# Conditioned transformer layer with two gated FFNs, delta-rule heads and pooling

A Trainium2 kernel in Tile, and a series of changes to it. Each change is traced through the code, then its result is given.

The kernel computes nine modulation vectors from `c` (seven of them while FFN1 runs) and runs FFN1, a mixer of four gated delta-rule heads and four pooling groups, FFN2 and a final norm over 1024 tokens in two halves of 512. Large products use a high and a low float32r part per operand: ScalarE writes the high part, VectorE the remainder, and `mm3` adds three TensorE products in one PSUM bank. At start-up `ada_quarter` yields two columns of `mod[0]`, `mod[1]` and `acol[0]` at a time, so that `modulate` and `first_mm` can begin FFN1 before all columns exist. PSUM is shared by tags `mm` (2), `aux` (3), `rec` (1) and `po` (2), which use all eight banks that the Trainium skill's page "PSUM — Partial Sum Buffer" counts; each `hpool` tag has one slot. The framework orders all accesses from the tiles' reads and writes, and a slot passes to its next tile once every access to the old one is done.

## The inputs

The reference program's inputs, by name, type and shape:

~~~text
x: float32 [1, 1024, 1024]
c: float32 [1, 1024]
w_ada: float32 [1, 1024, 9216]
b_ada: float32 [1, 9216]
norm_ffn1: float32 [1, 1024]
ffn1_gate: float32 [1, 1024, 2816]
ffn1_up: float32 [1, 1024, 2816]
ffn1_down: float32 [1, 2816, 1024]
norm_mix: float32 [1, 1024]
w_in: float32 [1, 1024, 2568]
conv_w: float32 [1, 4, 1536]
a_log: float32 [1, 4]
dt_bias: float32 [1, 4]
gdn_norm: float32 [1, 128]
pool_w: float32 [1, 4, 128, 128]
pool_scale: float32 [1, 512]
w_out: float32 [1, 1024, 1024]
norm_ffn2: float32 [1, 1024]
ffn2_gate: float32 [1, 1024, 2816]
ffn2_up: float32 [1, 1024, 2816]
ffn2_down: float32 [1, 2816, 1024]
final_norm: float32 [1024]
~~~

## The kernel

This version passes the check below.

~~~python
from contextlib import ExitStack
import concourse.bass as bass
import concourse.tile as tile
from concourse import mybir
from concourse._compat import with_exitstack
from concourse.masks import make_identity
F32 = mybir.dt.float32
F32R = mybir.dt.float32r
AF = mybir.ActivationFunctionType
ALU = mybir.AluOpType
AX = mybir.AxisListType
P = 128
D = 1024
T = 1024
HT = 512
KT = D // P
DFF = 2816
NH = 4
NBH = 4
EPS = 1e-6
GROUPS = [(0, 4), (4, 4), (8, 4), (12, 4), (16, 3), (19, 3)]
WINDOWS = (2, 4, 8, 16)
@with_exitstack
def hybrid_layer_kernel(
    ctx: ExitStack,
    tc: tile.TileContext,
    x, c, w_ada, b_ada, norm_ffn1, ffn1_gate, ffn1_up, ffn1_down, norm_mix, w_in, conv_w,
    a_log, dt_bias, gdn_norm, pool_w, pool_scale, w_out, norm_ffn2, ffn2_gate, ffn2_up,
    ffn2_down, final_norm, out,
):
    nc = tc.nc
    V, S, G, PE = nc.vector, nc.scalar, nc.gpsimd, nc.tensor
    uid = [0]
    def nm(s):
        uid[0] += 1
        return f"{s}_{uid[0]}"
    const = ctx.enter_context(tc.tile_pool(name="const", bufs=1))
    apool = ctx.enter_context(tc.tile_pool(name="apool", bufs=1))
    hpool = ctx.enter_context(tc.tile_pool(name="hpool", bufs=1))
    gpool = ctx.enter_context(tc.tile_pool(name="gpool", bufs=1))
    rawp = ctx.enter_context(tc.tile_pool(name="rawp", bufs=4))
    splitp = ctx.enter_context(tc.tile_pool(name="splitp", bufs=6))
    work = ctx.enter_context(tc.tile_pool(name="work", bufs=2))
    small = ctx.enter_context(tc.tile_pool(name="small", bufs=4))
    psum = ctx.enter_context(tc.tile_pool(name="psum", bufs=2, space=bass.MemoryType.PSUM))
    dram = ctx.enter_context(tc.tile_pool(name="dram", bufs=1, space=bass.MemoryType.DRAM))
    def bank(tag="mm"):
        bufs = {"mm": 2, "aux": 3, "rec": 1, "po": 2}[tag]
        return psum.tile([P, HT], F32, tag=tag, bufs=bufs, name=nm(tag))
    def pm():
        return work.tile([P, HT], F32, tag="pm", bufs=4, name=nm("pm"))
    def cvt(n=HT):
        return work.tile([P, n], F32, tag="cv", bufs=4, padded_shape=[P, 528], name=nm("cv"))
    def gtile(i, dt=F32):
        return gpool.tile([P, HT], dt, tag=f"G{i}", name=nm(f"G{i}"))
    def atile(i):
        return apool.tile([P, HT], F32, tag=f"A{i}", name=nm(f"A{i}"))
    def htile(k, h):
        return hpool.tile([P, 2, HT], F32R, tag=f"H{k}_{h}", name=nm(f"H{k}_{h}"))
    def cst(shape, name):
        return const.tile(shape, F32, tag=name, name=name)
    ident = cst([P, P], "ident")
    make_identity(nc, ident)
    ones = cst([P, P], "ones")
    G.memset(ones, 1.0)
    mgt = cst([P, P], "mgt")
    G.affine_select(out=mgt, in_=ones, pattern=[[-1, P]], compare_op=ALU.is_gt, fill=0.0, base=0, channel_multiplier=1)
    mle = cst([P, P], "mle")
    G.affine_select(out=mle, in_=ones, pattern=[[1, P]], compare_op=ALU.is_ge, fill=0.0, base=0, channel_multiplier=-1)
    LEVELS = [16, 32, 64]
    lmask = cst([P, 3, P], "lmask")
    V.memset(lmask, 0.0)
    for i, s in enumerate(LEVELS):
        nb = P // (2 * s)
        v = lmask[:, i].rearrange("p (b two s) -> p b two s", two=2, s=s)[:, :, 0, :]
        o = ones.rearrange("p (b two s) -> p b two s", two=2, s=s)[:, :, 0, :]
        G.affine_select(out=v, in_=o, pattern=[[-2 * s, nb], [0, s]], compare_op=ALU.is_ge, fill=0.0, base=-s, channel_multiplier=1)
        G.affine_select(out=v, in_=v, pattern=[[2 * s, nb], [0, s]], compare_op=ALU.is_ge, fill=0.0, base=2 * s - 1, channel_multiplier=-1)
    ratio = cst([P, 4, 16], "ratio")
    V.memset(ratio, 1.0)
    for g, w in enumerate(WINDOWS):
        for t in range(w - 1):
            V.memset(ratio[:, g, t : t + 1], float(w) / (t + 1))
    epsc = cst([P, 1], "epsc")
    V.memset(epsc, EPS)
    neghalf = cst([P, 8], "neghalf")
    V.memset(neghalf, -0.5)
    crow = gtile(0)[0:8, 0:P]
    nc.sync.dma_start(out=crow, in_=c.rearrange("a (k p) -> (a k) p", p=P))
    xs = {}
    xv = x.rearrange("a (n p) d -> p (a n) d", p=P)
    A = {}
    def load_x(h):
        for n in range(4):
            if h == 0:
                t = hpool.tile([P, D], F32, tag=f"H{n}_1", name=nm("x"))
                nc.sync.dma_start(out=t, in_=xv[:, n])
                xs[h, n] = (t[:, 0:HT], t[:, HT:D])
            else:
                t = (gtile(8 + 2 * n), gtile(9 + 2 * n))
                for b in range(2):
                    nc.sync.dma_start(out=t[b], in_=xv[:, 4 + n, b * HT : (b + 1) * HT])
                xs[h, n] = t
    load_x(0)
    rows = gtile(2)[:, 0:P]
    rows2 = gtile(3)[0:48, 0:P]
    for lo, hi, v in ((0, 72, b_ada), (72, 80, norm_ffn1), (80, 88, norm_mix), (88, 96, norm_ffn2), (96, 100, pool_scale)):
        nc.gpsimd.dma_start(out=rows[lo:hi], in_=v.rearrange("a (k p) -> (a k) p", p=P))
    nc.gpsimd.dma_start(out=rows[100:101], in_=gdn_norm)
    nc.gpsimd.dma_start(out=rows2, in_=conv_w.rearrange("a j (k p) -> (a j k) p", p=P))
    cols = cst([P, 101], "cols")
    ccols = cst([P, 48], "ccols")
    cs = cst([P, 8], "cs")
    ps = bank("po")
    PE.transpose(ps[:, 0:8], crow, ident[0:8, 0:8])
    S.activation(cs, ps[:, 0:8], AF.Silu)
    ps = bank("po")
    PE.transpose(ps[:, 0:101], rows[0:101, :], ident[0:101, 0:101])
    PE.transpose(ps[:, 128:176], rows2, ident[0:48, 0:48])
    V.tensor_copy(cols, ps[:, 0:101])
    V.tensor_copy(ccols, ps[:, 128:176])
    def transpose_x(h):
        ss = small.tile([P, 2, 4], F32, tag="xss", bufs=2, name=nm("xss"))
        for n in range(4):
            for b in range(2):
                junk = cvt()
                if h == 0:
                    V.tensor_tensor_reduce(out=junk, in0=xs[h, n][b], in1=xs[h, n][b], scale=1.0, scalar=0.0, op0=ALU.mult, op1=ALU.add, accum_out=ss[:, b, n : n + 1])
                else:
                    S.activation(junk, xs[h, n][b], AF.Square, accum_out=ss[:, b, n : n + 1])
        rx = small.tile([P, 4], F32, tag="rx", bufs=2, name=nm("rx"))
        V.tensor_tensor(rx, ss[:, 0], ss[:, 1], op=ALU.add)
        S.activation(rx, rx, AF.Sqrt, bias=epsc, scale=1.0 / D)
        V.reciprocal(rx, rx)
        diag = cvt()
        for n in range(4):
            V.tensor_scalar(diag[:, n * P : (n + 1) * P], ident, rx[:, n : n + 1], None, op0=ALU.mult)
        for d in range(KT):
            ps = bank("aux")
            for n in range(4):
                PE.transpose(ps[:, n * P : (n + 1) * P], xs[h, n][d // 4][:, (d % 4) * P : (d % 4 + 1) * P], ident)
            A[d, h] = atile(d + 8 * h)
            S.copy(A[d, h], ps)
        ps = bank("aux")
        PE.matmul(ps, lhsT=ones, rhs=diag, start=True, stop=True)
        R = work.tile([P, HT], F32, tag="U", bufs=4, name=nm("R"))
        S.copy(R, ps)
        return R
    mod = [cst([P, 8], f"mod{j}") for j in range(9)]
    acol = [cst([P, 8], f"acol{i}") for i in range(3)]
    wav = w_ada.rearrange("a (k p) m -> p (a k) m", p=P)
    def ada_quarter(q):
        acc = work.tile([P, 2, 256], F32, tag="U", bufs=4, name=nm("ada"))
        tiles = []
        for i in range(4):
            t = hpool.tile([P, 2, 2, 256], F32, tag=f"H{4 + i}_0", name=nm("adah"))
            for k in range(2):
                nc.sync.dma_start(out=t[:, k], in_=w_ada.rearrange("a (k p) (j m) -> p (a k) j m", p=P, m=D)[:, 2 * i + k, 0:2, q * 256 : (q + 1) * 256])
            tiles.append(t)
        for k in range(KT):
            raw = tiles[k // 2][:, k % 2]
            if k == 0:
                V.tensor_scalar(acc, raw, cs[:, 0:1], None, op0=ALU.mult)
            else:
                V.scalar_tensor_tensor(acc, raw, cs[:, k : k + 1], acc, op0=ALU.mult, op1=ALU.add)
        ps = bank("aux")
        for j in range(2):
            for i in range(2):
                PE.transpose(ps[:, (2 * j + i) * P : (2 * j + i + 1) * P], acc[:, j, i * P : (i + 1) * P], ident)
        red = small.tile([P, 4], F32, tag="red", name=nm("red"))
        V.tensor_reduce(red, ps.rearrange("p (m k) -> p m k", k=P), axis=AX.X, op=ALU.add)
        for j in range(2):
            sl = slice(q * 2, q * 2 + 2)
            V.tensor_tensor(mod[j][:, sl], red[:, 2 * j : 2 * j + 2], cols[:, j * 8 + q * 2 : j * 8 + q * 2 + 2], op=ALU.add)
        V.scalar_tensor_tensor(acol[0][:, sl], mod[1][:, sl], 1.0, cols[:, 72 + q * 2 : 74 + q * 2], op0=ALU.add, op1=ALU.mult)
    def ada_chunk(j, ch):
        m0 = j * D + ch * 512
        acc = work.tile([P, HT], F32, tag="U", bufs=4, name=nm("ada"))
        for k in range(KT):
            raw = rawp.tile([P, HT], F32, tag="raw", name=nm("adaw"))
            nc.sync.dma_start(out=raw, in_=wav[:, k, m0 : m0 + 512])
            if k == 0:
                V.tensor_scalar(acc, raw, cs[:, 0:1], None, op0=ALU.mult)
            else:
                V.scalar_tensor_tensor(acc, raw, cs[:, k : k + 1], acc, op0=ALU.mult, op1=ALU.add)
        ps = bank("aux")
        for i in range(4):
            PE.transpose(ps[:, i * P : (i + 1) * P], acc[:, i * P : (i + 1) * P], ident)
        red = small.tile([P, 4], F32, tag="red", name=nm("red"))
        V.tensor_reduce(red, ps.rearrange("p (m k) -> p m k", k=P), axis=AX.X, op=ALU.add)
        V.tensor_tensor(mod[j][:, ch * 4 : ch * 4 + 4], red, cols[:, j * 8 + ch * 4 : j * 8 + ch * 4 + 4], op=ALU.add)
    fg = [cst([P, 8], f"fg{i}") for i in range(2)]
    def make_acol(i, ch):
        sl = slice(ch * 4, ch * 4 + 4)
        V.scalar_tensor_tensor(acol[i][:, sl], mod[3 * i + 1][:, sl], 1.0, cols[:, 72 + 8 * i + ch * 4 : 76 + 8 * i + ch * 4], op0=ALU.add, op1=ALU.mult)
    def wunit(src):
        n = src.shape[1]
        raw = rawp.tile([P, 4, P], F32, tag="raw", name=nm("raw"))
        nc.sync.dma_start(out=raw[:, :n], in_=src)
        ws = splitp.tile([P, 2, 4, P], F32R, tag="split", name=nm("split"))
        S.copy(ws[:, 0, :n], raw[:, :n])
        V.tensor_tensor(ws[:, 1, :n], raw[:, :n], ws[:, 0, :n].bitcast(F32), op=ALU.subtract)
        return ws
    def wcol(w, j, off=0):
        v = w.rearrange("a (k p) f -> p (a k) f", p=P)
        return [wunit(v[:, 4 * u : 4 * u + 4, off + j * P : off + (j + 1) * P]) for u in range(2)]
    def mm3(ps, ws, j, mv, first, last):
        PE.matmul(ps, lhsT=ws[:, 0, j], rhs=mv[0], start=first, stop=False)
        PE.matmul(ps, lhsT=ws[:, 0, j], rhs=mv[1], start=False, stop=False)
        PE.matmul(ps, lhsT=ws[:, 1, j], rhs=mv[0], start=False, stop=last)
    def hi_lo(dst, src):
        S.copy(dst[0], src)
        V.tensor_tensor(dst[1], src, dst[0].bitcast(F32), op=ALU.subtract)
    H = {}
    def norm_scale(acc):
        ps = bank("aux")
        PE.matmul(ps, lhsT=ones, rhs=acc, start=True, stop=True)
        R = work.tile([P, HT], F32, tag="U", bufs=4, name=nm("R"))
        S.activation(R, ps, AF.Sqrt, bias=epsc, scale=1.0 / D)
        V.reciprocal(R, R)
        return R
    def modulate(h, R, i, src, ks=range(KT)):
        for k in ks:
            xn = pm()
            a, b = acol[i][:, k : k + 1], mod[3 * i][:, k : k + 1]
            V.scalar_tensor_tensor(xn, src[k, h], a, R, op0=ALU.mult, op1=ALU.mult)
            ht = htile(k, h)
            H[k, h] = ht
            S.activation(ht[:, 0], xn, AF.Identity, bias=b)
            V.scalar_tensor_tensor(ht[:, 1], xn, b, ht[:, 0].bitcast(F32), op0=ALU.add, op1=ALU.subtract)
    def sq_add(acc, src, first):
        if first:
            S.activation(acc, src, AF.Square)
        else:
            sq = cvt()
            S.activation(sq, src, AF.Square)
            G.tensor_tensor(acc, acc, sq, op=ALU.add)
    def new_acc():
        return work.tile([P, HT], F32, tag="U", bufs=4, name=nm("acc"))
    def proj(ps, units, h):
        for k in range(KT):
            mm3(ps, units[k // 4], k % 4, (H[k, h][:, 0], H[k, h][:, 1]), k == 0, k == KT - 1)
    def ffn(wg, wu, wd, gate, hooks, after_half, kt_outer=False):
        wdv = wd.rearrange("a (f p) d -> p (a f) d", p=P)
        def silu(ps):
            s = cvt()
            S.activation(s, ps, AF.Silu)
            return s
        def glu(i, h, ps, s):
            g32 = pm()
            V.tensor_tensor(g32, ps, s, op=ALU.mult)
            gts[i, h] = (gtile(4 * i + 2 * h, F32R), gtile(4 * i + 2 * h + 1, F32R))
            hi_lo(gts[i, h], g32)
        for gi, (f0, nf) in enumerate(GROUPS):
            gts = {}
            i0 = 0
            if gi == 0 and kt_outer:
                for f in range(2):
                    for h in range(2):
                        glu(f, h, pss[f, 1, h], silu(pss[f, 0, h]))
                i0 = 2
            elif gi == 0:
                ug, uu, ug1 = wcol(wg, f0), wcol(wu, f0), wcol(wg, f0 + 1)
                s = {}
                for h in range(2):
                    for i, u in ((0, ug), (None, uu), (1, ug1)):
                        ps = bank()
                        proj(ps, u, h)
                        if i is None:
                            glu(0, h, ps, s[0, h])
                        else:
                            s[i, h] = silu(ps)
                uu1 = wcol(wu, f0 + 1)
                for h in range(2):
                    ps = bank()
                    proj(ps, uu1, h)
                    glu(1, h, ps, s[1, h])
                i0 = 2
            for i in range(i0, nf):
                for hk in hooks.get(f0 + i, ()):
                    hk()
                ug, uu = wcol(wg, f0 + i), wcol(wu, f0 + i)
                s = []
                for h in range(2):
                    ps = bank()
                    proj(ps, ug, h)
                    s.append(silu(ps))
                for h in range(2):
                    ps = bank()
                    proj(ps, uu, h)
                    glu(i, h, ps, s[h])
            last = gi == len(GROUPS) - 1
            def down(u, d, h):
                ps = bank()
                for i in range(nf):
                    mm3(ps, u, i, gts[i, h], i == 0, i == nf - 1)
                V.scalar_tensor_tensor(A[d, h], ps, gate[:, d : d + 1], A[d, h], op0=ALU.mult, op1=ALU.add)
            if not last:
                for d in range(KT):
                    u = wunit(wdv[:, f0 : f0 + nf, d * P : (d + 1) * P])
                    for h in range(2):
                        down(u, d, h)
            else:
                for h in range(2):
                    st = after_half[0](h)
                    for d in range(KT):
                        u = wunit(wdv[:, f0 : f0 + nf, d * P : (d + 1) * P])
                        down(u, d, h)
                        after_half[1](h, d, st)
                    after_half[2](h, st)
    def make_fg(i, j):
        V.tensor_scalar(fg[i], mod[j], 0.5, None, op0=ALU.mult)
    def w0_units(u):
        return [[wunit(w.rearrange("a (k p) f -> p (a k) f", p=P)[:, 4 * u : 4 * u + 4, f * P : (f + 1) * P]) for w in (ffn1_gate, ffn1_up)] for f in range(2)]
    def first_mm(h, ks):
        for k in ks:
            for f in range(2):
                for m in range(2):
                    mm3(pss[f, m, h], w0[f][m], k % 4, (H[k, h][:, 0], H[k, h][:, 1]), k == 0, k == KT - 1)
    pss = {(f, m, 0): bank("po" if f else "mm") for f in range(2) for m in range(2)}
    R0 = transpose_x(0)
    ada_quarter(0)
    w0 = w0_units(0)
    modulate(0, R0, 0, A, range(0, 2))
    first_mm(0, range(0, 2))
    ada_quarter(1)
    modulate(0, R0, 0, A, range(2, 4))
    load_x(1)
    first_mm(0, range(2, 4))
    R1 = transpose_x(1)
    modulate(1, R1, 0, A, range(0, 4))
    ada_quarter(2)
    ada_quarter(3)
    for f in range(2):
        for m in range(2):
            pss[f, m, 1] = bank("rec" if f + m == 2 else "aux")
    first_mm(1, range(0, 4))
    w0 = w0_units(1)
    modulate(0, R0, 0, A, range(4, 8))
    first_mm(0, range(4, 8))
    modulate(1, R1, 0, A, range(4, 8))
    first_mm(1, range(4, 8))
    hooks1 = {}
    seq = [(j, ch) for j in (2, 4, 3, 5, 7, 6, 8) for ch in range(2)]
    for i, (j, ch) in enumerate(seq):
        hooks1[2 + i] = [lambda j=j, ch=ch: ada_chunk(j, ch)]
    hooks1[3].append(lambda: make_fg(0, 2))
    hooks1[8] += [lambda: make_acol(1, 0), lambda: make_acol(1, 1)]
    hooks1[14] += [lambda: make_acol(2, 0), lambda: make_acol(2, 1)]
    hooks1[15].append(lambda: make_fg(1, 8))
    park = {}
    def mid1(h, d, acc):
        sq_add(acc, A[d, h], d == 0)
        park[d, h] = dram.tile([P, HT], F32, tag=f"park{d}_{h}", name=nm("park"))
        G.dma_start(out=park[d, h], in_=A[d, h])
    def end1(i):
        def f(h, acc):
            modulate(h, norm_scale(acc), i, A)
        return f
    ffn(
        ffn1_gate, ffn1_up, ffn1_down, fg[0],
        hooks1,
        (lambda h: new_acc(), mid1, end1(1)), kt_outer=True,
    )
    wba = cst([P, KT, 8], "wba")
    nc.sync.dma_start(out=wba, in_=w_in.rearrange("a (k p) f -> p (a k) f", p=P)[:, :, 2048:2056])
    wbs = const.tile([P, KT, 16], F32R, tag="wbs", name="wbs")
    S.copy(wbs[:, :, 0:8], wba)
    V.tensor_tensor(wbs[:, :, 8:16], wba, wbs[:, :, 0:8].bitcast(F32), op=ALU.subtract)
    dtb = cst([P, 4], "dtb")
    nc.sync.dma_start(out=dtb, in_=dt_bias.partition_broadcast(P).rearrange("p a h -> p (a h)"))
    alg = cst([P, 4], "alg")
    nc.sync.dma_start(out=alg, in_=a_log.partition_broadcast(P).rearrange("p a h -> p (a h)"))
    pw = cst([P, 4, P], "pw")
    nc.sync.dma_start(out=pw, in_=pool_w.rearrange("a g i o -> i (a g) o"))
    bas = {}
    def proj_ba(h):
        ps = bank()
        for k in range(KT):
            PE.matmul(ps[0:16], lhsT=wbs[:, k], rhs=H[k, h][:, 0], start=(k == 0), stop=False)
            PE.matmul(ps[0:16], lhsT=wbs[:, k], rhs=H[k, h][:, 1], start=False, stop=(k == KT - 1))
        bas[h] = gtile(14 + h)
        S.copy(bas[h][0:16], ps[0:16])
    beta = cst([P, NH, 8], "beta")
    gg = cst([P, NH, 8], "gg")
    ex = cst([P, 3, NH, 8], "ex")
    def gates():
        ps = bank("aux")
        for n in range(8):
            PE.transpose(ps[:, n * 16 : n * 16 + 16], bas[n // 4][0:16, (n % 4) * P : (n % 4 + 1) * P], ident[0:16, 0:16])
        gt = pm()
        off = [192]
        sb = gt[:, 0:128].rearrange("p (n j) -> p n j", j=16)
        V.tensor_copy(sb, ps[:, 0:128].rearrange("p (n j) -> p n j", j=16))
        bt = gt[:, 128:192].rearrange("p (n j) -> p n j", j=8)
        V.tensor_tensor(bt, sb[:, :, 0:8], sb[:, :, 8:16], op=ALU.add)
        bv = bt[:, :, 0:4].rearrange("p n h -> p h n")
        av = bt[:, :, 4:8].rearrange("p n h -> p h n")
        def t32():
            off[0] += 32
            return gt[:, off[0] - 32 : off[0]].rearrange("p (h n) -> p h n", n=8)
        e = t32()
        S.activation(beta, bv, AF.Sigmoid)
        xx = t32()
        V.tensor_tensor(xx, av, dtb.unsqueeze(2).broadcast_to([P, NH, 8]), op=ALU.add)
        ax = t32()
        V.scalar_tensor_tensor(ax, xx, -1.0, xx, op0=ALU.mult, op1=ALU.max)
        nea = gt[:, 400:404]
        S.activation(e, ax, AF.Exp, scale=-1.0)
        S.activation(nea, alg, AF.Exp)
        s1, s2, pl = t32(), t32(), t32()
        V.tensor_scalar(s2, e, 2.0, None, op0=ALU.add)
        V.reciprocal(s2, s2)
        V.tensor_tensor(s1, e, s2, op=ALU.mult)
        V.tensor_tensor(s2, s1, s1, op=ALU.mult)
        V.tensor_scalar(pl, s2, 2.0 / 17, None, op0=ALU.mult)
        for kk in (15, 13, 11, 9, 7, 5, 3):
            V.scalar_tensor_tensor(pl, pl, 2.0 / kk, s2, op0=ALU.add, op1=ALU.mult)
        V.scalar_tensor_tensor(pl, pl, 2.0, s1, op0=ALU.add, op1=ALU.mult)
        V.tensor_scalar(xx, xx, 0.0, None, op0=ALU.max)
        V.tensor_tensor(xx, xx, pl, op=ALU.add)
        V.tensor_scalar(nea, nea, -1.0, None, op0=ALU.mult)
        V.tensor_tensor(gg, xx, nea.unsqueeze(2).broadcast_to([P, NH, 8]), op=ALU.mult)
        ps = bank("aux")
        gv = gg.rearrange("p h n -> p (h n)")
        for i, m in enumerate((mle, mgt, ones)):
            PE.matmul(ps[:, i * 32 : i * 32 + 32], lhsT=m, rhs=gv, start=True, stop=True)
        S.activation(ex.rearrange("p i h n -> p (i h n)"), ps[:, 0:96], AF.Exp)
    qk = {}
    carry = cst([P, 12, 3], "carry")
    pcarry = cst([P, 4, 16], "pcarry")
    def conv_tile(ps, ct, h, dst):
        cv = cvt(528)
        if h == 0:
            V.memset(cv[:, 13:16], 0.0)
            S.copy(carry[:, ct], ps[:, 509:512])
        else:
            S.copy(cv[:, 13:16], carry[:, ct])
        S.copy(cv[:, 16:528], ps)
        acc = cvt()
        V.tensor_scalar(acc, cv[:, 16:528], ccols[:, 36 + ct : 37 + ct], None, op0=ALU.mult)
        for j in range(3):
            V.scalar_tensor_tensor(acc, cv[:, 13 + j : 525 + j], ccols[:, j * 12 + ct : j * 12 + ct + 1], acc, op0=ALU.mult, op1=ALU.add)
        S.activation(dst, acc, AF.Silu)
    def qkv_dst(hd, which, h):
        if which < 2:
            t = atile(4 * (hd % 3) + 2 * which + h)
        else:
            t = gtile(12 + h)
        qk[hd, which, h] = t
        return t
    def proj_qkv(hd, first=False):
        order = [0, 1, 2]
        if first:
            us = [wcol(w_in, 4 * w + hd) for w in order]
            for h in range(2):
                for w in order:
                    ps = bank()
                    proj(ps, us[w], h)
                    conv_tile(ps, 4 * w + hd, h, qkv_dst(hd, w, h))
                proj_ba(h)
        else:
            for w in order:
                u = wcol(w_in, 4 * w + hd)
                for h in range(2):
                    ps = bank()
                    proj(ps, u, h)
                    conv_tile(ps, 4 * w + hd, h, qkv_dst(hd, w, h))
    zs = {}
    def proj_z(hd):
        u = wcol(w_in, 12 + hd)
        for h in range(2):
            ps = bank()
            proj(ps, u, h)
            zs[hd, h] = work.tile([P, HT], F32, tag="zs", bufs=4, name=nm("zs"))
            S.activation(zs[hd, h], ps, AF.Silu)
    mix = {}
    b4 = [P, NBH, P]
    def v4(t):
        return t.rearrange("p (n j) -> p n j", n=NBH)
    def bc_cols(cl):
        return cl.unsqueeze(2).broadcast_to(b4)
    def bc_mask(m):
        return m.unsqueeze(1).broadcast_to(b4)
    def blk(t, n):
        return t[:, n * P : (n + 1) * P]
    def sm(shape, tag, bufs=3):
        return work.tile(shape, F32, tag=tag, bufs=bufs, name=nm(tag))
    def full(t):
        return t.rearrange("(n x) -> n x", x=16512)[:, 0:16384].rearrange("n (p c) -> p n c", c=P)
    def diag_blocks(t):
        return t.rearrange("(m y) -> m y", y=2064)[:, 0:2048].rearrange("m (r c) -> m r c", c=P)[:, :, 0:16]
    ones16 = ones[0:64, 0:16].unsqueeze(1).broadcast_to([64, 16, 16])
    XD = {}
    zt = cvt()
    V.memset(zt, 0.0)
    for par in range(2):
        for h in range(2):
            XD[par, h] = dram.tile([4 * 16512], F32, tag=f"xd{par}{h}", name=f"xd{par}{h}")
            G.dma_start(out=full(XD[par, h]), in_=v4(zt))
    def gdn_base(hd, sts):
        ub, xb, tb = (pm()[0:64, 0:256].rearrange("p (r c) -> p r c", c=16) for _ in range(3))
        for h in range(2):
            ud = dram.tile([4 * 16512], F32, tag=f"ud{h}", bufs=2, name=nm("ud"))
            nc.sync.dma_start(out=full(ud), in_=v4(sts[h]["U"]))
            dv = diag_blocks(ud)
            nc.sync.dma_start(out=ub[32 * h : 32 * h + 32], in_=dv)
        G.affine_select(out=xb, in_=ones16, pattern=[[1, 16], [-1, 16]], compare_op=ALU.is_equal, fill=0.0, base=0, channel_multiplier=0)
        for j in range(15, 0, -1):
            shp = [64, j, 16 - j]
            t = tb[:, 0:j, j:16]
            V.tensor_tensor(t, ub[:, 0:j, j : j + 1].broadcast_to(shp), xb[:, j : j + 1, j:16].broadcast_to(shp), op=ALU.mult)
            V.tensor_tensor(xb[:, 0:j, j:16], xb[:, 0:j, j:16], t, op=ALU.subtract)
        for h in range(2):
            dv = diag_blocks(XD[hd % 2, h])
            nc.sync.dma_start(out=dv, in_=xb[32 * h : 32 * h + 32])
            X = gset(hd, 2, h)
            nc.sync.dma_start(out=v4(X), in_=full(XD[hd % 2, h]))
            sts[h]["X"] = X
    def gdn_levels(hd, h, st):
        U, X = st["U"], st["X"]
        for i in range(4, 7):
            XT = pm()
            if i < 6:
                V.transpose(XT, X)
            else:
                ps = bank("aux")
                for n in range(4):
                    PE.transpose(blk(ps, n), blk(X, n), ident)
                S.copy(XT, ps)
            ps = bank("aux")
            for n in range(4):
                PE.matmul(blk(ps, n), lhsT=blk(U, n), rhs=blk(XT, n), start=True, stop=True)
            W = pm()
            V.tensor_tensor(v4(W), v4(ps), bc_mask(lmask[:, i - 4]), op=ALU.mult)
            psx = bank("aux")
            for n in range(4):
                PE.matmul(blk(psx, n), lhsT=blk(W, n), rhs=blk(X, n), start=True, stop=True)
            V.tensor_tensor(X, X, psx, op=ALU.subtract)
    def gdn_pre(hd, h):
        q, k, v = (qk[hd, w, h] for w in range(3))
        ns = slice(4 * h, 4 * h + 4)
        st = {}
        rhs = pm()
        G.tensor_tensor(v4(rhs), bc_mask(mle), bc_cols(gg[:, hd, ns]), op=ALU.mult)
        ps = bank("aux")
        PE.matmul(ps, lhsT=mgt, rhs=rhs, start=True, stop=True)
        dec = pm()
        S.activation(dec, ps, AF.Exp)
        G.affine_select(out=v4(dec), in_=v4(dec), pattern=[[0, NBH], [1, P]], compare_op=ALU.is_ge, fill=0.0, base=0, channel_multiplier=-1)
        ss = sm([P, 8], "ss", 4)
        junk = sm([P, P], "junk", 1)
        ktok = gset(hd, 0, h)
        ps = bank("aux")
        for n in range(4):
            PE.transpose(blk(ps, n), blk(k, n), ident)
        S.copy(ktok, ps)
        for n in range(4):
            S.activation(junk, blk(ktok, n), AF.Square, accum_out=ss[:, n : n + 1])
        ps = bank("aux")
        for n in range(4):
            PE.transpose(blk(ps, n), blk(q, n), ident)
        for n in range(4):
            S.activation(junk, blk(ps, n), AF.Square, accum_out=ss[:, 4 + n : 5 + n])
        V.tensor_scalar(ss, ss, EPS, None, op0=ALU.add)
        r = sm([P, 8], "r", 4)
        G.tensor_tensor(r, ss, neghalf, op=ALU.pow)
        sq = sm([P, 4], "sq", 4)
        V.tensor_tensor(sq, ss[:, 0:4], r[:, 0:4], op=ALU.mult)
        w = sm([P, 4], "w", 4)
        V.tensor_tensor(w, r[:, 0:4], r[:, 0:4], op=ALU.mult)
        V.tensor_tensor(w, w, beta[:, hd, ns], op=ALU.mult)
        nw = sm([P, 4], "nw", 4)
        V.tensor_scalar(nw, w, -1.0, None, op0=ALU.mult)
        nwe = sm([P, 4], "nwe", 4)
        V.tensor_tensor(nwe, nw, ex[:, 1, hd, ns], op=ALU.mult)
        rq2 = sm([P, 4], "rq2", 4)
        rq = sm([P, 4], "rq", 4)
        V.tensor_scalar(rq, r[:, 4:8], P ** -0.5, None, op0=ALU.mult)
        V.tensor_tensor(rq2, rq, rq, op=ALU.mult)
        vp = gset(hd, 1, h)
        ps = bank("aux")
        for n in range(4):
            PE.transpose(blk(ps, n), blk(v, n), ident)
        V.tensor_tensor(v4(vp), v4(ps), bc_cols(sq), op=ALU.mult)
        psk = bank("aux")
        for n in range(4):
            PE.matmul(blk(psk, n), lhsT=blk(k, n), rhs=blk(k, n), start=True, stop=True)
        dw = pm()
        V.tensor_tensor(v4(dw), v4(dec), bc_cols(w), op=ALU.mult)
        U = sm([P, HT], "U", 4)
        V.tensor_tensor(U, psk, dw, op=ALU.mult)
        psq = bank("aux")
        for n in range(4):
            PE.matmul(blk(psq, n), lhsT=blk(k, n), rhs=blk(q, n), start=True, stop=True)
        pt = gset(hd, 3, h)
        V.tensor_tensor(pt, psq, dec, op=ALU.mult)
        st.update(q=q, k=k, ktok=ktok, vp=vp, pt=pt, U=U, nw=nw, nwe=nwe, rq=rq, rq2=rq2)
        return st
    def gset(hd, i, h):
        j = 2 * i + h
        if hd % 2 == 0:
            return atile(12 + j) if j < 4 else gtile(j - 4)
        return gtile(4 + j)
    state = {}
    def gdn_rec(hd, h, st):
        if h == 0:
            s0 = sm([P, P], "S", 2)
            V.memset(s0, 0.0)
            state[hd] = s0
        po1, po2 = bank("po"), bank("po")
        ns = slice(4 * h, 4 * h + 4)
        for n in range(4):
            g = 4 * h + n
            s0 = state[hd]
            ps = bank("rec")
            PE.matmul(blk(ps, 0), lhsT=blk(st["k"], n), rhs=s0, start=True, stop=True)
            R = sm([P, P], "Rr", 2)
            V.scalar_tensor_tensor(R, blk(ps, 0), ex[:, 0, hd, g : g + 1], blk(st["vp"], n), op0=ALU.mult, op1=ALU.subtract)
            PE.matmul(blk(po1, n), lhsT=blk(st["q"], n), rhs=s0, start=True, stop=True)
            PE.matmul(blk(ps, 1), lhsT=blk(st["X"], n), rhs=R, start=True, stop=True)
            v3 = sm([P, P], "v3", 2)
            V.tensor_scalar(v3, blk(ps, 1), st["nwe"][:, n : n + 1], None, op0=ALU.mult)
            v2 = sm([P, P], "v2", 2)
            S.mul(v2, blk(ps, 1), st["nw"][:, n : n + 1])
            PE.matmul(blk(ps, 2), lhsT=blk(st["ktok"], n), rhs=v3, start=True, stop=True)
            s1 = sm([P, P], "S", 2)
            V.scalar_tensor_tensor(s1, s0, ex[:, 2, hd, g : g + 1], blk(ps, 2), op0=ALU.mult, op1=ALU.add)
            PE.matmul(blk(po2, n), lhsT=blk(st["pt"], n), rhs=v2, start=True, stop=True)
            state[hd] = s1
        o = st["vp"]
        V.tensor_tensor(v4(o), v4(po1), bc_cols(ex[:, 0, hd, ns]), op=ALU.mult)
        V.tensor_tensor(o, o, po2, op=ALU.add)
        oss = sm([P, 4], "oss", 2)
        junk = sm([P, P], "junk", 1)
        for n in range(4):
            S.activation(junk, blk(o, n), AF.Square, accum_out=oss[:, n : n + 1])
        sc = sm([P, 4], "sc", 2)
        V.scalar_tensor_tensor(sc, oss, 1.0 / P, st["rq2"], op0=ALU.mult, op1=ALU.mult)
        V.tensor_scalar(sc, sc, EPS, None, op0=ALU.add)
        G.tensor_tensor(sc, sc, neghalf[:, 0:4], op=ALU.pow)
        V.tensor_tensor(sc, sc, st["rq"], op=ALU.mult)
        V.tensor_tensor(v4(o), v4(o), bc_cols(sc), op=ALU.mult)
        ps = po1
        for n in range(4):
            PE.transpose(blk(ps, n), blk(o, n), ident)
        mix[hd, h] = gtile(14 + h) if hd == 0 else atile(2 + 2 * hd + h)
        V.scalar_tensor_tensor(mix[hd, h], ps, cols[:, 100:101], zs[hd, h], op0=ALU.mult, op1=ALU.mult)
    def gdn_head(hd):
        sts = [gdn_pre(hd, h) for h in range(2)]
        gdn_base(hd, sts)
        return sts
    def gdn_tail(hd, sts):
        for h in range(2):
            gdn_levels(hd, h, sts[h])
        proj_z(hd)
        for h in range(2):
            gdn_rec(hd, h, sts[h])
    def pool_groups():
        pend = []
        def finish():
            g, h, po = pend.pop()
            ps = bank()
            PE.matmul(ps, lhsT=pw[:, g], rhs=po, start=True, stop=True)
            mix[4 + g, h] = gtile(h) if g == 3 else atile(10 + 2 * g + h)
            S.mul(mix[4 + g, h], ps, cols[:, 96 + g : 97 + g])
        for g in range(4):
            w = WINDOWS[g]
            u = wcol(w_in, 16 + g, 8)
            for h in range(2):
                ps = bank()
                proj(ps, u, h)
                p = cvt(528)
                if h == 0:
                    V.memset(p[:, 0:16], 0.0)
                    S.copy(pcarry[:, g], ps[:, 496:512])
                else:
                    S.copy(p[:, 0:16], pcarry[:, g])
                S.copy(p[:, 16:528], ps)
                if pend:
                    finish()
                ab = [cvt(528), cvt(528)]
                cur, sh, lo = p, 1, 0
                for lev in range(g + 1):
                    nxt = ab[lev % 2]
                    lo += sh
                    G.tensor_tensor(nxt[:, lo:528], cur[:, lo:528], cur[:, lo - sh : 528 - sh], op=ALU.add)
                    cur = nxt
                    sh *= 2
                if h == 0:
                    V.tensor_tensor(cur[:, 16:32], cur[:, 16:32], ratio[:, g], op=ALU.mult)
                po = ab[(g + 1) % 2][:, 16:528]
                V.scalar_tensor_tensor(po, cur[:, 16:528], 1.0 / w, p[:, 16:528], op0=ALU.mult, op1=ALU.subtract)
                pend.append((g, h, po))
        finish()
    proj_qkv(0, first=True)
    gates()
    gs = {0: gdn_head(0)}
    proj_qkv(1)
    for hd in range(NH):
        if hd + 1 < NH:
            gs[hd + 1] = gdn_head(hd + 1)
        gdn_tail(hd, gs[hd])
        if hd + 2 < NH:
            proj_qkv(hd + 2)
    pool_groups()
    mixs = {}
    def mix_split(k, h):
        t = htile(k, h)
        hi_lo((t[:, 0], t[:, 1]), mix[k, h])
        mixs[k, h] = (t[:, 0], t[:, 1])
    for h in range(2):
        for k in (4, 5, 6, 7, 0, 1, 2):
            mix_split(k, h)
    acc = new_acc()
    tmp = {}
    wov = w_out.rearrange("a (k p) f -> p (a k) f", p=P)
    for d in range(KT):
        tmp[d] = gtile((2, 3, 12, 13, 0, 1, 14, 15)[d])
        G.dma_start(out=tmp[d], in_=park[d, 0])
    for d in range(KT):
        u = wcol(w_out, d)
        ps = bank()
        order = [4, 5, 6, 7, 0, 1, 2]
        for i, k in enumerate(order):
            mm3(ps, u[k // 4], k % 4, mixs[k, 0], i == 0, i == len(order) - 1)
        V.scalar_tensor_tensor(tmp[d], ps, mod[5][:, d : d + 1], tmp[d], op0=ALU.mult, op1=ALU.add)
    mix_split(3, 0)
    for d in range(KT):
        u = wunit(wov[:, 3:4, d * P : (d + 1) * P])
        ps = bank()
        mm3(ps, u, 0, mixs[3, 0], True, True)
        A[d, 0] = atile((4, 5, 6, 7, 12, 13, 14, 15)[d])
        V.scalar_tensor_tensor(A[d, 0], ps, mod[5][:, d : d + 1], tmp[d], op0=ALU.mult, op1=ALU.add)
        sq_add(acc, A[d, 0], d == 0)
    mix_split(3, 1)
    modulate(0, norm_scale(acc), 2, A)
    acc = new_acc()
    for d in range(KT):
        A[d, 1] = atile((0, 1, 2, 3, 10, 11, 8, 9)[d])
        G.dma_start(out=A[d, 1], in_=park[d, 1])
    for d in range(KT):
        u = wcol(w_out, d)
        ps = bank()
        for k in range(KT):
            mm3(ps, u[k // 4], k % 4, mixs[k, 1], k == 0, k == KT - 1)
        V.scalar_tensor_tensor(A[d, 1], ps, mod[5][:, d : d + 1], A[d, 1], op0=ALU.mult, op1=ALU.add)
        sq_add(acc, A[d, 1], d == 0)
    modulate(1, norm_scale(acc), 2, A)
    fn = []
    for b in range(2):
        fn.append(work.tile([P, HT], F32, tag="zs", bufs=4, name=nm("fn")))
        nc.sync.dma_start(out=fn[b], in_=final_norm[b * HT : (b + 1) * HT].partition_broadcast(P))
    outv = out.rearrange("a (n p) d -> p (a n) d", p=P)
    def final(h, st):
        for n in range(4):
            pss = [bank("po"), bank("po")]
            ssq = sm([P, 2], "fss", 2)
            junk = cvt()
            for b in range(2):
                for i in range(4):
                    PE.transpose(blk(pss[b], i), blk(A[4 * b + i, h], n), ident)
                S.activation(junk, pss[b], AF.Square, accum_out=ssq[:, b : b + 1])
            r = sm([P, 1], "fr", 2)
            V.tensor_tensor(r, ssq[:, 0:1], ssq[:, 1:2], op=ALU.add)
            S.activation(r, r, AF.Sqrt, bias=epsc, scale=1.0 / D)
            V.reciprocal(r, r)
            for b in range(2):
                o = pm()
                V.scalar_tensor_tensor(o, pss[b], r, fn[b], op0=ALU.mult, op1=ALU.mult)
                G.dma_start(out=outv[:, 4 * h + n, b * HT : (b + 1) * HT], in_=o)
    ffn(ffn2_gate, ffn2_up, ffn2_down, fg[1], {}, (lambda h: None, lambda h, d, st: None, final))
_INS = ['x', 'c', 'w_ada', 'b_ada', 'norm_ffn1', 'ffn1_gate', 'ffn1_up', 'ffn1_down', 'norm_mix', 'w_in', 'conv_w',
        'a_log', 'dt_bias', 'gdn_norm', 'pool_w', 'pool_scale', 'w_out', 'norm_ffn2', 'ffn2_gate', 'ffn2_up',
        'ffn2_down', 'final_norm']
def kernel(**inputs):
    import numpy as _np
    import concourse.bacc as _bacc
    from concourse.bass_utils import run_bass_kernel_spmd as _run
    nc = _bacc.Bacc("TRN2", target_bir_lowering=False, num_devices=1)
    arrays, args = {}, []
    for name in _INS:
        a = _np.ascontiguousarray(inputs[name])
        arrays[f"in_{name}"] = a
        args.append(nc.dram_tensor(f"in_{name}", a.shape, mybir.dt.from_np(a.dtype), kind="ExternalInput").ap())
    args.append(nc.dram_tensor("out_0", (1, T, D), F32, kind="ExternalOutput").ap())
    with tile.TileContext(nc) as tc:
        hybrid_layer_kernel(tc, *args)
    r = _run(nc, [arrays], core_ids=[0])
    return r.results[0]["out_0"]
~~~

## The check

Each version is built for the chip and then run in the instruction-level simulator with its race detector on. The run must end, and the outputs must be finite and agree with the reference within bounds. A version can fail by a data race (a PSUM bank conflict among them), a semaphore race, a deadlock, NaN or inf, wrong values, a read of memory that it has not written, or a refusal by the build. The simulator fills memory that was never written with NaN and refuses most reads of bytes that still belong to an earlier tile. Tile gives a tile its slot at its first write; tiles of one tag take their slots in the order in which the code first writes them, while other ready work may be reordered; a deadlock over slots is found when the kernel is built.

## Change 1, to the kernel above

~~~diff
--- before.py
+++ after.py
@@ -29,7 +29,17 @@
     ffn2_down, final_norm, out,
 ):
     nc = tc.nc
-    V, S, G, PE = nc.vector, nc.scalar, nc.gpsimd, nc.tensor
+    pinned = set()
+    class Pin:
+        def __init__(self, engine, key):
+            self.engine, self.key = engine, key
+        def __getattr__(self, name):
+            f = getattr(self.engine, name)
+            def g(*args, **kwargs):
+                ins = f(*args, **kwargs)
+                return tc.keep_in_program_order(ins) if self.key in pinned else ins
+            return g
+    V, S, G, PE = Pin(nc.vector, "V"), Pin(nc.scalar, "S"), nc.gpsimd, Pin(nc.tensor, "PE")
     uid = [0]
     def nm(s):
         uid[0] += 1
@@ -153,7 +163,7 @@
         acc = work.tile([P, 2, 256], F32, tag="U", bufs=4, name=nm("ada"))
         tiles = []
         for i in range(4):
-            t = hpool.tile([P, 2, 2, 256], F32, tag=f"H{4 + i}_0", name=nm("adah"))
+            t = hpool.tile([P, 2, 2, 256], F32, tag=f"H{4 + i}_{q // 3}", name=nm("adah"))
             for k in range(2):
                 nc.sync.dma_start(out=t[:, k], in_=w_ada.rearrange("a (k p) (j m) -> p (a k) j m", p=P, m=D)[:, 2 * i + k, 0:2, q * 256 : (q + 1) * 256])
             tiles.append(t)
@@ -220,6 +230,10 @@
         V.reciprocal(R, R)
         return R
     def modulate(h, R, i, src, ks=range(KT)):
+        pend = []
+        def low():
+            xn, b, ht = pend.pop(0)
+            V.scalar_tensor_tensor(ht[:, 1], xn, b, ht[:, 0].bitcast(F32), op0=ALU.add, op1=ALU.subtract)
         for k in ks:
             xn = pm()
             a, b = acol[i][:, k : k + 1], mod[3 * i][:, k : k + 1]
@@ -227,7 +241,11 @@
             ht = htile(k, h)
             H[k, h] = ht
             S.activation(ht[:, 0], xn, AF.Identity, bias=b)
-            V.scalar_tensor_tensor(ht[:, 1], xn, b, ht[:, 0].bitcast(F32), op0=ALU.add, op1=ALU.subtract)
+            pend.append((xn, b, ht))
+            if len(pend) > 2:
+                low()
+        while pend:
+            low()
     def sq_add(acc, src, first):
         if first:
             S.activation(acc, src, AF.Square)
@@ -255,9 +273,15 @@
             gts = {}
             i0 = 0
             if gi == 0 and kt_outer:
-                for f in range(2):
-                    for h in range(2):
-                        glu(f, h, pss[f, 1, h], silu(pss[f, 0, h]))
+                s1 = []
+                for h in range(2):
+                    glu(0, h, pss[0, 1, h], silu(pss[0, 0, h]))
+                    s1.append(silu(pss[1, 0, h]))
+                uu1 = wcol(wu, f0 + 1)
+                for h in range(2):
+                    ps = bank()
+                    proj(ps, uu1, h)
+                    glu(1, h, ps, s1[h])
                 i0 = 2
             elif gi == 0:
                 ug, uu, ug1 = wcol(wg, f0), wcol(wu, f0), wcol(wg, f0 + 1)
@@ -310,14 +334,15 @@
                     after_half[2](h, st)
     def make_fg(i, j):
         V.tensor_scalar(fg[i], mod[j], 0.5, None, op0=ALU.mult)
+    first = ((0, 0, ffn1_gate), (0, 1, ffn1_up), (1, 0, ffn1_gate))
     def w0_units(u):
-        return [[wunit(w.rearrange("a (k p) f -> p (a k) f", p=P)[:, 4 * u : 4 * u + 4, f * P : (f + 1) * P]) for w in (ffn1_gate, ffn1_up)] for f in range(2)]
+        return {(f, m): wunit(w.rearrange("a (k p) f -> p (a k) f", p=P)[:, 4 * u : 4 * u + 4, f * P : (f + 1) * P]) for f, m, w in first}
     def first_mm(h, ks):
         for k in ks:
-            for f in range(2):
-                for m in range(2):
-                    mm3(pss[f, m, h], w0[f][m], k % 4, (H[k, h][:, 0], H[k, h][:, 1]), k == 0, k == KT - 1)
-    pss = {(f, m, 0): bank("po" if f else "mm") for f in range(2) for m in range(2)}
+            for f, m, _ in first:
+                mm3(pss[f, m, h], w0[f, m], k % 4, (H[k, h][:, 0], H[k, h][:, 1]), k == 0, k == KT - 1)
+    pinned.add("V")
+    pss = {(0, 0, 0): bank("mm"), (0, 1, 0): bank("mm"), (1, 0, 0): bank("po"), (0, 0, 1): bank("po"), (0, 1, 1): bank("rec")}
     R0 = transpose_x(0)
     ada_quarter(0)
     w0 = w0_units(0)
@@ -328,18 +353,18 @@
     load_x(1)
     first_mm(0, range(2, 4))
     R1 = transpose_x(1)
+    pss[1, 0, 1] = bank("aux")
     modulate(1, R1, 0, A, range(0, 4))
     ada_quarter(2)
+    first_mm(1, range(0, 4))
+    modulate(0, R0, 0, A, range(4, 6))
     ada_quarter(3)
-    for f in range(2):
-        for m in range(2):
-            pss[f, m, 1] = bank("rec" if f + m == 2 else "aux")
-    first_mm(1, range(0, 4))
+    modulate(0, R0, 0, A, range(6, 8))
     w0 = w0_units(1)
-    modulate(0, R0, 0, A, range(4, 8))
     first_mm(0, range(4, 8))
     modulate(1, R1, 0, A, range(4, 8))
     first_mm(1, range(4, 8))
+    pinned.clear()
     hooks1 = {}
     seq = [(j, ch) for j in (2, 4, 3, 5, 7, 6, 8) for ch in range(2)]
     for i, (j, ch) in enumerate(seq):
~~~

The change pins VectorE's start-up order, delays `modulate`'s low-half writes, starts three FFN1 products early instead of four, and runs the last `ada_quarter` later with its weights under other tags. Two things are to be checked: whether `aux` keeps a slot for `ada_quarter` while `pss[1, 0, 1]` is open, and whether the tiles tagged `H4_1` to `H7_1` are released before `modulate` writes there.

`aux` has three slots, and a tile takes one at its first write. `pss[1, 0, 1]` is first written in `first_mm(1, range(0, 4))`, after `ada_quarter(2)` in the code, and stays open until `s1.append(silu(pss[1, 0, h]))`. The other five `pss` tiles sit in `mm`, `po` and `rec` (2 + 2 + 1). When `ada_quarter(3)` transposes `acc`, one `aux` slot is held by `pss` and two are left for its one bank, which `V.tensor_reduce` gives back.

`q // 3` is 1 only for q = 3, so the last weights go to `H4_1` to `H7_1`, while `load_x(0)` uses `H0_1` to `H3_1`. Tile i is read by the accumulations for k = 2i and 2i + 1. These stand before `modulate(1, R1, 0, A, range(4, 8))` and take nothing from it, so each slot is released and `S.activation(ht[:, 0], xn, AF.Identity, bias=b)` can take it.

The pinned VectorE order asks for no later slot: `modulate` keeps at most three `xn` in four `pm` slots and empties `pend` before it returns.

Verdict: it passes the check.

Result: the version passed the check.

## Change 2, on top of change 1

~~~diff
--- before.py
+++ after.py
@@ -353,9 +353,11 @@
     load_x(1)
     first_mm(0, range(2, 4))
     R1 = transpose_x(1)
-    pss[1, 0, 1] = bank("aux")
     modulate(1, R1, 0, A, range(0, 4))
     ada_quarter(2)
+    for f in range(2):
+        for m in range(2):
+            pss[f, m, 1] = bank("rec" if f + m == 2 else "aux")
     first_mm(1, range(0, 4))
     modulate(0, R0, 0, A, range(4, 6))
     ada_quarter(3)
~~~

The change removes the single `aux` bank taken for `pss[1, 0, 1]` and instead assigns all four second-half `pss` entries, three from `aux` and one from `rec`, after `ada_quarter(2)`. Two things are to be checked: whether `ada_quarter(3)` can obtain an `aux` slot after `first_mm(1, range(0, 4))`, and whether every `pss` entry that `ffn` reads is the bank `first_mm` accumulated into.

`first` names the products (0, 0), (0, 1) and (1, 0), and the new loop gives each an `aux` tile for h = 1. `first_mm(1, range(0, 4))` writes all three, with `start` at k = 0; `stop` comes only at k = 7, in `first_mm(1, range(4, 8))`. That is 3 of 3 slots held. `ada_quarter(3)` then needs one more for `PE.transpose` of `acc`, and finds none.

`ffn` reads `pss[0, 0, h]`, `pss[0, 1, h]` and `pss[1, 0, h]`. The loop stands before both `first_mm(1, ...)` calls, so each key names one bank throughout; this place holds.

The circle closes at the first. The three banks are freed by `silu` and `glu` after k = 7. Steps k = 6 and 7 need `H[6, 1]` and `H[7, 1]`, for which `modulate` reads columns 6 and 7 of `acol[0]`. Those columns follow `V.tensor_reduce` of the `aux` bank that `ada_quarter(3)` cannot get. Pinned VectorE also keeps the low halves of `w0_units(1)` behind that reduction, so the two `mm` banks stay open too.

Verdict: it deadlocks.

Result: the version deadlocked.

~~~text
DeadlockException: Deadlock detected!
Tile aux_137_627 (needed by I-628, InstMatmult from kernel.py::39) is waiting for a slot of tag 'aux' of pool 'psum' (bufs=3); all of that tag's slots are held by aux_124_556, aux_125_557, aux_126_558.
Tile mm_171_784 (needed by I-785, InstMatmult from kernel.py::39) is waiting for a slot of tag 'mm' of pool 'psum' (bufs=2); all of that tag's slots are held by mm_10_179, mm_11_180.
Tile raw_194_889 (needed by I-890, InstDMACopy from kernel.py::209) is waiting for a slot of tag 'raw' of pool 'rawp' (bufs=4); all of that tag's slots are held by raw_143_647, raw_145_652, raw_147_657, raw_192_884.
[cut]
~~~

## Change 3, to the kernel above

~~~diff
--- before.py
+++ after.py
@@ -335,8 +335,10 @@
         for m in range(2):
             pss[f, m, 1] = bank("rec" if f + m == 2 else "aux")
     first_mm(1, range(0, 4))
+    modulate(0, R0, 0, A, range(4, 6))
+    ada_quarter(3)
+    modulate(0, R0, 0, A, range(6, 8))
     w0 = w0_units(1)
-    modulate(0, R0, 0, A, range(4, 8))
     first_mm(0, range(4, 8))
     modulate(1, R1, 0, A, range(4, 8))
     first_mm(1, range(4, 8))
~~~

The change splits the first half's `modulate` over `range(4, 8)` into two calls, puts an `ada_quarter(3)` call between them, and moves both ahead of `w0_units(1)`. Two things are to be checked: whether `H4_0` and `H5_0` are free when that `ada_quarter(3)` loads its weights, and whether an `aux` slot is free for its transposes while the second-half `pss` banks are open.

`hpool` has `bufs=1`, so `H4_0` and `H5_0` are one slot each. `modulate(0, R0, 0, A, range(4, 6))` writes `H[4, 0]` and `H[5, 0]` there. Their readers are `first_mm(0, range(4, 8))` and also every FFN1 `proj` with h = 0, from f = 2 to f = 21. The added `ada_quarter(3)` comes on top of the call that follows `ada_quarter(2)`, and its first two weight tiles need these same two slots.

Every `proj` sums k = 0 to 7, so it needs `H[6, 0]` and `H[7, 0]`. `modulate(0, R0, 0, A, range(6, 8))` writes them from columns 6 and 7 of `acol[0]` and `mod[0]`, which the added call rewrites. That rewrite needs the accumulations over the weights, the weights need `H4_0` and `H5_0`, and these wait for `proj`. The circle is closed.

In `aux`, `pss[0, 0, 1]`, `pss[0, 1, 1]` and `pss[1, 0, 1]` hold 3 of 3 slots, so the transposes have none either. They read `acc`, which needs the weights, so the load is stopped first.

Verdict: it deadlocks.

Result: the version deadlocked.

~~~text
DeadlockException: Deadlock detected!
Tile adah_141_666 (needed by I-667, InstDMACopy from kernel.py::158) is waiting for a slot of tag 'H4_0' of pool 'hpool' (bufs=1); all of that tag's slots are held by H4_0_137_657.
Tile adah_142_669 (needed by I-670, InstDMACopy from kernel.py::158) is waiting for a slot of tag 'H5_0' of pool 'hpool' (bufs=1); all of that tag's slots are held by H5_0_139_662.
Tile adaw_188_887 (needed by I-888, InstDMACopy from kernel.py::181) is waiting for a slot of tag 'raw' of pool 'rawp' (bufs=4); all of that tag's slots are held by adaw_184_875, adaw_185_878, adaw_186_881, adaw_187_884.
If the tiles on a line above must be live at the same time, raise bufs= for their tag or give some of them another tag.
  line 789, in kernel: with tile.TileContext(nc) as tc:
~~~

## Change 4, on top of change 1

~~~diff
--- before.py
+++ after.py
@@ -163,7 +163,7 @@
         acc = work.tile([P, 2, 256], F32, tag="U", bufs=4, name=nm("ada"))
         tiles = []
         for i in range(4):
-            t = hpool.tile([P, 2, 2, 256], F32, tag=f"H{4 + i}_{q // 3}", name=nm("adah"))
+            t = hpool.tile([P, 2, 2, 256], F32, tag=f"H{4 + i}_0", name=nm("adah"))
             for k in range(2):
                 nc.sync.dma_start(out=t[:, k], in_=w_ada.rearrange("a (k p) (j m) -> p (a k) j m", p=P, m=D)[:, 2 * i + k, 0:2, q * 256 : (q + 1) * 256])
             tiles.append(t)
~~~

The change puts the weight tiles of all four `ada_quarter` calls under the tags `H4_0` to `H7_0`, where the last call had used `H4_1` to `H7_1`. Two things are to be checked: whether `H[4, 0]` and `H[5, 0]` release their slots before `ada_quarter(3)` loads its weights, and whether the pinned VectorE order lets `ada_quarter(3)` finish before the instructions that need its results.

In the version it starts from, `modulate(0, R0, 0, A, range(4, 6))` stands directly before `ada_quarter(3)` and writes `H[4, 0]` and `H[5, 0]`. Each tag of `hpool` has one slot. These tiles are read by `first_mm(0, range(4, 8))` and then by FFN1's `proj` for h = 0 up to f = 21. With tag `f"H{4 + i}_0"`, the first two weight tiles of `ada_quarter(3)` ask for exactly these slots, which are still held.

VectorE's pinned order is: accumulations of `ada_quarter(3)`, products of `modulate(0, R0, 0, A, range(6, 8))`, subtractions of `w0_units(1)`. The first accumulation reads the `H4_0` weights, so all that follow it stop as well.

The circle: `H4_0` waits for `proj`; `proj` sums over k = 0 to 7 and needs `H[6, 0]`; that needs column 6 of `acol[0]`; the column needs `ada_quarter(3)`, which waits for `H4_0`. Without the low halves of `w0_units(1)`, `first_mm(0, range(4, 8))` cannot end either, so `pss[0, 0, 0]` and `pss[0, 1, 0]` keep 2 of 2 `mm` slots from `proj(ps, uu1, h)`.

Verdict: it deadlocks.

Result: the version deadlocked.

~~~text
DeadlockException: Deadlock detected!
Tile mm_168_781 (needed by I-782, InstMatmult from kernel.py::39) is waiting for a slot of tag 'mm' of pool 'psum' (bufs=2); all of that tag's slots are held by mm_10_179, mm_11_180.
Tile adaw_178_847 (needed by I-848, InstDMACopy from kernel.py::191) is waiting for a slot of tag 'raw' of pool 'rawp' (bufs=4); all of that tag's slots are held by adaw_177_844, raw_140_644, raw_142_649, raw_144_654.
Tile adah_130_604 (needed by I-605, InstDMACopy from kernel.py::168) is waiting for a slot of tag 'H4_0' of pool 'hpool' (bufs=1); all of that tag's slots are held by H4_0_126_595.
Tile adah_131_607 (needed by I-608, InstDMACopy from kernel.py::168) is waiting for a slot of tag 'H5_0' of pool 'hpool' (bufs=1); all of that tag's slots are held by H5_0_128_599.
[cut]
~~~

## Change 5, to the kernel above

~~~diff
--- before.py
+++ after.py
@@ -29,7 +29,17 @@
     ffn2_down, final_norm, out,
 ):
     nc = tc.nc
-    V, S, G, PE = nc.vector, nc.scalar, nc.gpsimd, nc.tensor
+    pinned = set()
+    class Pin:
+        def __init__(self, engine, key):
+            self.engine, self.key = engine, key
+        def __getattr__(self, name):
+            f = getattr(self.engine, name)
+            def g(*args, **kwargs):
+                ins = f(*args, **kwargs)
+                return tc.keep_in_program_order(ins) if self.key in pinned else ins
+            return g
+    V, S, G, PE = Pin(nc.vector, "V"), Pin(nc.scalar, "S"), nc.gpsimd, Pin(nc.tensor, "PE")
     uid = [0]
     def nm(s):
         uid[0] += 1
@@ -153,7 +163,7 @@
         acc = work.tile([P, 2, 256], F32, tag="U", bufs=4, name=nm("ada"))
         tiles = []
         for i in range(4):
-            t = hpool.tile([P, 2, 2, 256], F32, tag=f"H{4 + i}_0", name=nm("adah"))
+            t = hpool.tile([P, 2, 2, 256], F32, tag=f"H{4 + i}_{q // 3}", name=nm("adah"))
             for k in range(2):
                 nc.sync.dma_start(out=t[:, k], in_=w_ada.rearrange("a (k p) (j m) -> p (a k) j m", p=P, m=D)[:, 2 * i + k, 0:2, q * 256 : (q + 1) * 256])
             tiles.append(t)
@@ -220,6 +230,10 @@
         V.reciprocal(R, R)
         return R
     def modulate(h, R, i, src, ks=range(KT)):
+        pend = []
+        def low():
+            xn, b, ht = pend.pop(0)
+            V.scalar_tensor_tensor(ht[:, 1], xn, b, ht[:, 0].bitcast(F32), op0=ALU.add, op1=ALU.subtract)
         for k in ks:
             xn = pm()
             a, b = acol[i][:, k : k + 1], mod[3 * i][:, k : k + 1]
@@ -227,7 +241,11 @@
             ht = htile(k, h)
             H[k, h] = ht
             S.activation(ht[:, 0], xn, AF.Identity, bias=b)
-            V.scalar_tensor_tensor(ht[:, 1], xn, b, ht[:, 0].bitcast(F32), op0=ALU.add, op1=ALU.subtract)
+            pend.append((xn, b, ht))
+            if len(pend) > 2:
+                low()
+        while pend:
+            low()
     def sq_add(acc, src, first):
         if first:
             S.activation(acc, src, AF.Square)
~~~

The change wraps three engines in a `Pin` class whose `pinned` set stays empty, loads the last `ada_quarter`'s weights under `H4_1` to `H7_1`, and delays `modulate`'s low-half writes. Two things are to be checked: whether the four `pm` slots cover every `xn` still waiting in `pend`, and whether `H4_1` to `H7_1` are free for `ada_quarter(3)` and released before `modulate(1, R1, 0, A, range(4, 8))`.

`pend` gains one entry per k, and `low()` runs once its length exceeds 2. At the third k of a call it reaches three and `low()` serves the first; each later `xn` joins two waiting ones. At most three `xn` are pending when `low()` is due, against four `pm` slots, and `while pend:` empties the list before `modulate` returns. Every entry carries its own `xn`, `b` and `ht`, and `ht[:, 0]` is written before its `low()`, so the remainder is that of the same k.

`load_x(0)` puts `x` into `H0_1` to `H3_1`; `q // 3` sends only the last weights to `H4_1` to `H7_1`. `ada_quarter(3)` reads `cs`, `cols` and these weights, and its `aux` bank is first written before those of the second-half `pss`, so nothing in it waits on an `H` product. Tile i is last read at k = 2i + 1. `modulate(1, R1, 0, A, range(4, 8))` stands later, and its `S.activation` takes each slot after that read. Both places hold.

Verdict: it passes the check.

Result: the version passed the check.

## Change 6, on top of change 5

This one passes the check and is taken as given; later changes start from it.

~~~diff
--- before.py
+++ after.py
@@ -163,7 +163,7 @@
         acc = work.tile([P, 2, 256], F32, tag="U", bufs=4, name=nm("ada"))
         tiles = []
         for i in range(4):
-            t = hpool.tile([P, 2, 2, 256], F32, tag=f"H{4 + i}_{q // 3}", name=nm("adah"))
+            t = hpool.tile([P, 2, 2, 256], F32, tag=f"H{4 + i}_0", name=nm("adah"))
             for k in range(2):
                 nc.sync.dma_start(out=t[:, k], in_=w_ada.rearrange("a (k p) (j m) -> p (a k) j m", p=P, m=D)[:, 2 * i + k, 0:2, q * 256 : (q + 1) * 256])
             tiles.append(t)
@@ -230,10 +230,6 @@
         V.reciprocal(R, R)
         return R
     def modulate(h, R, i, src, ks=range(KT)):
-        pend = []
-        def low():
-            xn, b, ht = pend.pop(0)
-            V.scalar_tensor_tensor(ht[:, 1], xn, b, ht[:, 0].bitcast(F32), op0=ALU.add, op1=ALU.subtract)
         for k in ks:
             xn = pm()
             a, b = acol[i][:, k : k + 1], mod[3 * i][:, k : k + 1]
@@ -241,11 +237,7 @@
             ht = htile(k, h)
             H[k, h] = ht
             S.activation(ht[:, 0], xn, AF.Identity, bias=b)
-            pend.append((xn, b, ht))
-            if len(pend) > 2:
-                low()
-        while pend:
-            low()
+            V.scalar_tensor_tensor(ht[:, 1], xn, b, ht[:, 0].bitcast(F32), op0=ALU.add, op1=ALU.subtract)
     def sq_add(acc, src, first):
         if first:
             S.activation(acc, src, AF.Square)
~~~

## Change 7, on top of change 6

~~~diff
--- before.py
+++ after.py
@@ -163,7 +163,7 @@
         acc = work.tile([P, 2, 256], F32, tag="U", bufs=4, name=nm("ada"))
         tiles = []
         for i in range(4):
-            t = hpool.tile([P, 2, 2, 256], F32, tag=f"H{4 + i}_0", name=nm("adah"))
+            t = hpool.tile([P, 2, 2, 256], F32, tag=f"H{4 + i}_{q // 3}", name=nm("adah"))
             for k in range(2):
                 nc.sync.dma_start(out=t[:, k], in_=w_ada.rearrange("a (k p) (j m) -> p (a k) j m", p=P, m=D)[:, 2 * i + k, 0:2, q * 256 : (q + 1) * 256])
             tiles.append(t)
@@ -230,6 +230,10 @@
         V.reciprocal(R, R)
         return R
     def modulate(h, R, i, src, ks=range(KT)):
+        pend = []
+        def low():
+            xn, b, ht = pend.pop(0)
+            V.scalar_tensor_tensor(ht[:, 1], xn, b, ht[:, 0].bitcast(F32), op0=ALU.add, op1=ALU.subtract)
         for k in ks:
             xn = pm()
             a, b = acol[i][:, k : k + 1], mod[3 * i][:, k : k + 1]
@@ -327,6 +331,7 @@
             for f in range(2):
                 for m in range(2):
                     mm3(pss[f, m, h], w0[f][m], k % 4, (H[k, h][:, 0], H[k, h][:, 1]), k == 0, k == KT - 1)
+    pinned.add("V")
     pss = {(f, m, 0): bank("po" if f else "mm") for f in range(2) for m in range(2)}
     R0 = transpose_x(0)
     ada_quarter(0)
@@ -340,16 +345,18 @@
     R1 = transpose_x(1)
     modulate(1, R1, 0, A, range(0, 4))
     ada_quarter(2)
-    ada_quarter(3)
     for f in range(2):
         for m in range(2):
             pss[f, m, 1] = bank("rec" if f + m == 2 else "aux")
     first_mm(1, range(0, 4))
+    modulate(0, R0, 0, A, range(4, 6))
+    ada_quarter(3)
+    modulate(0, R0, 0, A, range(6, 8))
     w0 = w0_units(1)
-    modulate(0, R0, 0, A, range(4, 8))
     first_mm(0, range(4, 8))
     modulate(1, R1, 0, A, range(4, 8))
     first_mm(1, range(4, 8))
+    pinned.clear()
     hooks1 = {}
     seq = [(j, ch) for j in (2, 4, 3, 5, 7, 6, 8) for ch in range(2)]
     for i, (j, ch) in enumerate(seq):
~~~

The change pins VectorE's start-up order, moves `ada_quarter(3)` with its weights in `H4_1` to `H7_1` between two parts of `modulate`, and defines an uncalled `low`. Two things are to be checked: whether `H4_1` to `H7_1` are released before `modulate(1, R1, 0, A, range(4, 8))` writes there, and whether `ada_quarter(3)` can obtain an `aux` slot while the second-half `pss` banks are open.

`H4_1` to `H7_1` receive the weights of `ada_quarter(3)`, and their readers are its eight accumulations on VectorE. These need only `cs`, the loaded weights and `acc`, and they precede `modulate(1, R1, 0, A, range(4, 8))` in the pinned order. The four slots are therefore released in time; this place holds.

`aux` has three slots. The loop before `first_mm(1, range(0, 4))` gives `aux` to `pss[0, 0, 1]`, `pss[0, 1, 1]` and `pss[1, 0, 1]`, and `rec` to `pss[1, 1, 1]`. That `first_mm` writes k = 0 to 3 in all of them, and `stop` comes at k = 7, so 3 of 3 `aux` slots are held when `ada_quarter(3)` wants one for `PE.transpose`.

The banks are freed by `silu` and `glu` in `ffn`, after k = 7. That step needs `H[7, 1]`, hence column 7 of `acol[0]`, hence the reduction of the bank which `ada_quarter(3)` cannot get. Behind that pinned `V.tensor_reduce` also stand the subtractions of `w0_units(1)`, so its four weight tiles keep all four `raw` slots from `ada_chunk`.

Verdict: it deadlocks.

Result: the version deadlocked.

~~~text
DeadlockException: Deadlock detected!
Tile adaw_177_844 (needed by I-845, InstDMACopy from kernel.py::191) is waiting for a slot of tag 'raw' of pool 'rawp' (bufs=4); all of that tag's slots are held by raw_144_675, raw_146_680, raw_148_685, raw_150_690.
Tile aux_138_655 (needed by I-656, InstMatmult from kernel.py::39) is waiting for a slot of tag 'aux' of pool 'psum' (bufs=3); all of that tag's slots are held by aux_125_572, aux_126_573, aux_127_574.
If the tiles on a line above must be live at the same time, raise bufs= for their tag or give some of them another tag.
  line 804, in kernel: with tile.TileContext(nc) as tc:
~~~
